# A change to a kernel

A Trainium2 kernel in raw Bass. Each change is traced through the code before it is run; then its result is given, and at the end why.

## The inputs

From the reference program:

~~~python
D_MODEL = 1024
BATCH = 1
SEQ = 256
DEPTH = 2
CTX_LEN = 256
GRID_W = 64
N_MIXERS = 2
FFN_DIM = 2816
N_FOURIER_GROUPS = 4
FOURIER_GROUP_DIM = D_MODEL // N_FOURIER_GROUPS
RET_HEADS = 4
RET_QK_DIM = D_MODEL // RET_HEADS
RET_V_DIM = 2 * D_MODEL // RET_HEADS
RET_QK_TOTAL = RET_HEADS * RET_QK_DIM
RET_V_TOTAL = RET_HEADS * RET_V_DIM
RET_IN_DIM = 2 * RET_QK_TOTAL + 2 * RET_V_TOTAL
RET_CHUNK = 128
ROPE_BASE = 10000.0
N_MOD = 9
NORM_EPS = 1e-6
N_FOURIER_LAYERS = (DEPTH + N_MIXERS - 1) // N_MIXERS
N_RET_LAYERS = DEPTH // N_MIXERS
D_FF = 2816
HG_DK = 128
HG_HEADS = D_MODEL // HG_DK
HG_DV = D_MODEL // HG_HEADS
HG_WK = HG_HEADS * HG_DK
HG_WV = HG_HEADS * HG_DV
HG_CHUNK = 64
ATT_PATTERNS = ((128, 1), (512, 4), (2048, 16))
ATT_GROUPS = 3
ATT_HEADS = 4
ATT_DH = 128
ATT_W = ATT_GROUPS * ATT_HEADS * ATT_DH
ATT_OUT = ATT_HEADS * ATT_DH
ROPE_THETA = 10000.0
EPS = 1e-6
P_IN = sum(SPLIT_SIZES)
_drawn_inputs = setup_inputs
def setup_inputs(seed=0):
    out = dict(first_inputs(seed))
    for name, value in second_inputs(seed + 1).items():
        if name != "x":
            out[name + "_2"] = value
    return out
def setup_inputs(seed=0):
    import zlib
    import numpy as np
    out = dict(_drawn_inputs(seed))
    spreads = {}
    factors = {'ada_b': 2.926,
     'norm_g': 4.055,
     'four_b': 8.0,
     'hgrn_lb_logits_2': 3.436,
     'attn_q_norm_2': 8.0,
     'attn_k_norm_2': 8.0}
    for name, (base, spread) in spreads.items():
        noise = np.random.default_rng([zlib.crc32(name.encode()), seed]).standard_normal(out[name].shape)
        drawn = base * np.exp(spread * noise) if base else spread * noise
        out[name] = __import__('jax').numpy.asarray(drawn.astype(out[name].dtype))
    for name, factor in factors.items():
        out[name] = (out[name] * factor).astype(out[name].dtype)
    return out
~~~

## The kernel

This version passes the check below. Parts that the changes do not touch are left out, as marked.

~~~python
from contextlib import ExitStack
import numpy as np
import concourse.bass as bass
from concourse import mybir
F32 = mybir.dt.float32
F32R = mybir.dt.float32r
I32 = mybir.dt.int32
ALU = mybir.AluOpType
ACT = mybir.ActivationFunctionType
AXX = mybir.AxisListType.X
ds = bass.ds
P = 128
D = 1024
DC = D // P
SEQ = 256
# ... lines 16 to 19 left out
SLOTS = 4
# ... lines 21 to 23 left out
HH = 8
AG, AH = 3, 4
# ... lines 26 to 29 left out
def constants():
# ... lines 31 to 49 left out
    amask = np.concatenate(parts, 1)
# ... lines 51 to 56 left out
def build(nc, A, out, stop=None):
# ... lines 58 to 60 left out
    def phase(name, units, ks, blocks):
        assert units % SLOTS == 0
        first = sum(p["rounds"] for p in phases.values())
        phases[name] = dict(name=name, first=first, rounds=units // SLOTS, ks=ks, blocks=blocks)
        order.append(name)
    def columns(w, k0, ks, c0, per_round=SLOTS):
# ... lines 67 to 74 left out
    def ffn_phases(tag, gate, up, down):
        c0 = 0
# ... lines 77 to 105 left out
        for n, units, c0 in (("hq", 8, 0), ("hf", 8, 8), ("att_qk", 24, 32), ("hi", 8, 16), ("att_v", 12, 56), ("hg", 8, 24)):
# ... lines 107 to 135 left out
    def mixer_order():
# ... lines 137 to 140 left out
        def put(u, *item):
            side[u].append(item)
        put(QK, "keys", 0)
        for lv in range(8):
            u = QK + 4 * lv
            put(u, "decay", lv)
            put(u + 1, "totals", lv)
            for half in range(2):
                put(u + 2 + half, "pairs", lv, half)
                put(u + 2 + half, "keep", lv, half)
        put(QK + 32, "decay", 8)
        put(QK + 34, "cross", 0)
        for half in range(2):
            put(QK + 35 + half, "values", half)
            put(QK + 35 + half, "squares", half)
        for c in range(24):
# ... lines 157 to 164 stand in the diff
        put(HG, "hsum", 0)
        put(HG, "hroot", 0)
        for j in range(4):
            put(HG + 2 + j, "hspread", j)
            put(HG + 9 + 2 * j, "hgate", j)
# ... lines 170 to 177 stand in the diff
            yield from items
    V_AB0, V_NG, V_C = 0, 72, 120
    V_AB1, V_CC, V_FIN, V_FB, V_N1, V_NM = 128, 200, 208, 216, 224, 240
    V_N2, V_LB, V_ON, V_QN, V_KN = 256, 272, 288, 304, 310
    for l in range(DEPTH):
        T2 = 2 * SEQ if l == 0 else SEQ
        ffn(f"a{l}0", 2 * SEQ, (l, 2), norm(2 * SEQ, None, (l, 0), "split"))
# ... lines 185 to 205 left out
    with ExitStack() as ctx:
# ... lines 207 to 213 left out
        ones = sb("ones", [P, P])
        vec = sb("vec", [P, 3 * P])
# ... lines 216 to 218 left out
        eps = sb("eps", [P, 1])
        silu_g = [sb(f"silu_g{p}", [P, 512]) for p in range(2)]
        square = sb("square", [P, 512])
# ... lines 222 to 287 left out
        g_d = at("g_d", [P, HH, SEQ], 56)
        g_a = [at(f"g_a{j}", [P, 2, 3, P], 64 + 3 * j) for j in range(4)]
        a_qk = at("a_qk", [P, 24, SEQ], 76)
        vfm = at("vfm", [P, 4, SEQ], 100)
        a_s = at("a_s", [P, 1152], 104)
        g_rr = at("g_rr", [P, SEQ], 109)
        amask = at("amask", [P, 1152], 110)
# ... lines 295 to 301 stand in the diff
        ob_hi = at("ob_hi", [P, AH, SEQ], 48, F32R)
        ob_lo = at("ob_lo", [P, AH, SEQ], 52, F32R)
        gates_a = at("gates_a", [P, DC, SEQ], 64)
        gates_b = at("gates_b", [P, DC, SEQ], 32)
        oa_lo = [at(f"oa_lo{i}", [P, 4, SEQ], (72, 100)[i], F32R) for i in range(2)]
        m_hi = at("m_hi", [P, DC, SEQ], 76, F32R)
        m_lo = at("m_lo", [P, DC, SEQ], 84, F32R)
        m_f = [at(f"m_f{p}", [P, SEQ], 92 + p) for p in range(2)]
        m_t = [at(f"m_t{p}", [P, SEQ], 94 + p) for p in range(2)]
        tok_out = at("tok_out", [P, 2, D], 24)
        a_v = [w[:, 0:AG, DC:KMAX, :] for w in w_f32]
# ... lines 313 to 315 left out
        bank = [ctx.enter_context(nc.psum_tensor(f"bank{i}", [P, 512], F32)) for i in range(8)]
# ... lines 317 to 319 left out
        mm_done = [sem(f"mm_done{s}") for s in range(SLOTS)]
        bank_free = [sem(f"bank_free{s}") for s in range(SLOTS)]
# ... lines 322 to 356 left out
        att = {k: sem(f"att_{k}") for k in ("vf", "vt", "v", "sq", "ss", "rt", "rr", "sp", "tk", "rope", "s", "mx",
                                            "ex", "rs", "p", "pt", "pte", "o", "ohi", "olo")}
        hg = {k: sem(f"hg_{k}") for k in ("d", "mm", "cp", "x", "xe", "o", "oe", "sq", "ss", "rt", "rr", "sp",
# ... lines 360 to 370 left out
        next_ks = {n: (phases[order[i + 1]]["ks"] if i + 1 < len(order) else None) for i, n in enumerate(order)}
# ... lines 372 to 391 left out
        def rounds(eng, name, body, unroll=False):
            ph = phases[name]
            n, first = ph["rounds"], ph["first"]
# ... lines 395 to 410 left out
        def _(sp):
            def row(dst_tile, dst_row, src):
                n = src.shape[0]
                sp.dma_start(rows[dst_row:dst_row + n, dst_tile, :], src).then_inc(in_sem, 16)
            r1 = lambda ap: ap.rearrange("(r p) -> r p", p=P)
            r2 = lambda ap: ap.rearrange("l (r p) -> (l r) p", p=P)
            sp.dma_start(ident[:], const["ident"]).then_inc(in_sem, 16)
# ... lines 418 to 431 left out
            sp.dma_start(lg[:], A["ret_decay"].rearrange("a b h -> a (b h)").to_broadcast([P, 8])).then_inc(lg_landed, 16)
            for n, (j, k) in enumerate(first_order):
# ... lines 434 to 437 left out
                sp.dma_start(ada_first[DC * j + k][:], ada_source(0, j, k)).then_inc(first_landed[DC * j + k], 16)
            def load(name):
                ph = phases[name]
                extra = ada_slots(name, 6)
                def iteration(it):
                    r = it + ph["first"]
                    for s in range(SLOTS):
                        if type(r) is not int or r:
                            sp.wait_ge(lo_done[s], r)
                        sp.dma_start(raw[s][:, 0:ph["ks"], :], ph["blocks"](it, s)).then_inc(landed[s], 16)
                        if extra and SLOTS * r + s in extra:
                            m, l, j, k = extra[SLOTS * r + s]
                            if m >= 2:
                                sp.wait_ge(ada_used[m % 2], m // 2)
                            else:
                                sp.wait_ge(first_cols, 1)
                            sp.dma_start(ada_w[m % 2][:], ada_source(l, j, k)).then_inc(ada_landed[m % 2], 16)
# ... lines 455 to 460 left out
            for name in order:
                load(name)
                if name == order[0]:
                    sp.dma_start(dft[:], const["dft"]).then_inc(trig_landed, 16)
                    sp.dma_start(rope1[:], const["rope1"]).then_inc(trig_landed, 16)
                    sp.dma_start(dist[:], const["dist"]).then_inc(trig_landed, 16)
            sp.wait_ge(out_ready, 4)
            sp.dma_start(out[0].rearrange("(t p) d -> p t d", p=P), tok_out[:]).then_inc(out_sem, 16)
            sp.wait_ge(out_sem, 16)
        @block.tensor
        def _(pe):
# ... lines 472 to 476 left out
            def slot_ready(s, r):
                pe.wait_ge(lo_done[s], r + 1)
                pe.wait_ge(bank_free[s], r + 1)
# ... lines 480 to 485 left out
            def linear(name, moving, T, ready=None, across=False):
                ph = phases[name]
                ks, start = ph["ks"], 0
                tokens = T if callable(T) else (lambda s: T)
                reduces = row_ends(name)
                def one(it, first=False):
# ... lines 492 to 505 left out
                    for s in range(SLOTS):
# ... lines 507 to 518 left out
                        mm.then_inc(mm_done[s], 1)
# ... lines 520 to 559 left out
            def root_sum(a):
# ... lines 561 to 563 left out
                if a["act_from"]:
                    pe.wait_ge(ss_done, a["ss"] + 1)
# ... lines 566 to 582 left out
            def do_first(a):
# ... lines 584 to 588 left out
                for half in range(2):
                    pe.wait_ge(bank_free[half], 1)
# ... lines 591 to 677 left out
            def do_mixer(a):
                l = a["l"]
                moving, ready = normed(a["norm"])
                attended = pair(ob_hi, ob_lo, SEQ)
                def unit(ph, it, s):
                    name = f"{ph}{l}"
                    p = phases[name]
                    if name == f"hq{l}" and it == 0:
                        if s == 0:
                            for k0, k1 in [(0, DC)]:
                                for s in range(SLOTS):
                                    if k0 == 0:
                                        slot_ready(s, p["first"])
# ... lines 691 to 695 left out
                                    if k1 == DC:
                                        mm.then_inc(mm_done[s], 1)
                        return
                    if ph == "br_b":
                        pe.wait_ge(att["olo"], AH * (l + 1))
                    slot_ready(s, p["first"] + it)
                    for k in range(p["ks"]):
                        mm = block_mm(s, k, p["ks"], SEQ, *(attended if ph == "br_b" else moving)(s, k))
                    mm.then_inc(mm_done[s], 1)
                def row_sum(row, last, b, sq, s_):
                    pe.matmul(bank[b][:, 0:SEQ], onehot[:, P - 1 - row:2 * P - 1 - row], sq, start=(row == 0),
                              stop=(row == last)).then_inc(s_, 1)
                def row_spread(row, b, e, rr):
                    return pe.matmul(bank[b][:, e * SEQ:(e + 1) * SEQ], ident[:, row:row + 1].to_broadcast([P, P]), rr,
                                     start=True, stop=True)
                def sum_(c):
                    if c == 0:
                        pe.wait_ge(onehot_ready, 1)
# ... lines 714 to 731 stand in the diff
                    pe.wait_ge(att["vf"], 4 * (n + 1))
                    bank6_free()
                    if i == 0:
                        pe.wait_ge(att["rt"], 2 * (l + 1))
                    for t in range(2):
                        for s in range(SLOTS):
                            mm = pe.transpose(bank[6 + t][:, s * P:(s + 1) * P], vfm[:, s, t * P:(t + 1) * P], ident[:])
                        mm.then_inc(att["vt"], 1)
                    turns[0] += 2
                def scores(hh):
                    n = AH * l + hh
                    if hh == 0:
# ... lines 744 to 748 left out
                    for g in range(AG):
                        q, kk = a_qk[:, 4 * g + hh, :], a_qk[:, 12 + 4 * g + hh, :]
                        mm = pe.matmul(bank[4][:, g * P:(g + 1) * P], q[:, 0:P], kk[:, 0:P], start=True, stop=True)
                    mm.then_inc(att["s"], 1)
                    for g in range(AG):
                        q, kk = a_qk[:, 4 * g + hh, :], a_qk[:, 12 + 4 * g + hh, :]
# ... lines 755 to 758 left out
                def turn_probs(hh):
                    n = AH * l + hh
# ... lines 761 to 769 left out
                def attend(hh):
# ... lines 771 to 783 left out
                def pairs(lv, half):
                    pe.wait_ge(hg["d"], 9 * l + lv + 1)
                    for b in (2 * half, 2 * half + 1):
                        if half or lv:
                            pe.wait_ge(hg["cp"], 32 * l + 4 * lv + b - 1)
                        elif l:
                            pe.wait_ge(att["pte"], 3 * AH * l)
# ... lines 791 to 818 left out
                def hsum(_):
                    pe.wait_ge(hg["oe"], 4 * l + 4)
                    pe.wait_ge(att["v"], turns[0])
                    for h in range(HH):
                        row_sum(h, HH - 1, 7, g_pr[:, h, :], hg["ss"])
                def hspread(j):
                    if j == 0:
                        pe.wait_ge(hg["rr"], l + 1)
# ... lines 827 to 829 left out
                    row_spread(2 * j + 1, 7, 1, g_rr[:]).then_inc(hg["sp"], 1)
                steps_ = dict(unit=unit, sum=sum_, spread=spread, turn=turn, scores=scores, turn_probs=turn_probs,
                              attend=attend, pairs=pairs, cross=cross, values=values, hsum=hsum, hspread=hspread)
# ... lines 833 to 852 left out
        def _(act):
            link = Link(act, links["act"])
            def split_hi(s, r, ks):
                if ks is None:
                    return
                act.wait_ge(landed[s], 16 * (r + 1))
                act.copy(whi[s][:, 0:ks, :], raw[s][:, 0:ks, :]).then_inc(hi_done[s], 1)
            def stream(name, evacuate=None):
                def body(r, ahead, it):
                    for s in range(SLOTS):
                        act.wait_ge(mm_done[s], r + 1)
# ... lines 864 to 869 left out
            act.activation(sil_c[:, :, 1], vec[:, V_CC:V_CC + DC], ACT.Silu).then_inc(silc, 1)
# ... lines 871 to 873 left out
            def do_first(a):
                split_hi(0, 0, DC)
                take_root(a)
                for half in range(2):
                    act.wait_ge(first_mm, half + 1)
                    act.copy(ada_rows[0:4, half * 512:(half + 1) * 512], bank[half][0:4, :]).then_inc(bank_free[half], 1)
# ... lines 880 to 887 left out
            def take_dft(g):
                for i in (4 * g, 4 * g + 1):
                    act.wait_ge(f_a, i + 1)
                    act.copy(four_a[:, i % 4, g, :], bank[4 + i % 3][:]).then_inc(f_ae, 1)
            def do_norm(a):
# ... lines 893 to 897 left out
                for k in range(DC):
                    for st in range(a["streams"]):
# ... lines 900 to 902 left out
                        if a["mode"] == "split2":
                            act.copy(xn2_hi[:, k, :], t2_full[:, k, :]).then_inc(xhi, 1)
# ... lines 905 to 907 left out
                        if a["mode"] == "plain":
                            act.activation(t_full[:, k, c], t_full[:, k, c], ACT.Identity, bias=shift).then_inc(plain, 1)
                        else:
                            act.activation(xn_hi[:, k, c], t_full[:, k, c], ACT.Identity, bias=shift).then_inc(xhi, 1)
# ... lines 912 to 915 left out
            def do_ffn(a):
                T = a["T"]
                for half in range(2):
                    q0, r0 = gu_rounds(a["f"], half), phases[f"{a['tag']}gu{half}"]["first"]
                    def gate(it, s, r):
                        if s % 2 == 0:
                            act.wait_ge(h_done[s // 2], it + (q0 + 1))
                            act.activation(silu_g[s // 2][:, 0:T], bank[s][:, 0:T], ACT.Silu).then_inc(bank_free[s], 1)
# ... lines 924 to 927 left out
            def do_fourier(a):
                take_dft(3)
                for j in range(16):
                    act.wait_ge(f_b, j + 1)
                    k, st = j // 2, j % 2
                    act.copy(xn_hi[:, k, st * SEQ:(st + 1) * SEQ], bank[4 + j % 4][:, 0:SEQ]).then_inc(f_hi, 1)
                stream("four")
            def do_retention(a):
                for h in range(RH):
# ... lines 937 to 940 left out
                    for c in range(2):
                        act.activation(r_m[:, 2 + c, :], dist[:], ACT.Exp, scale=lf, bias=lgb[:, 1 + c, h:h + 1])
                        e = act.activation(r_p[:, 2 + c, :], dist[:], ACT.Exp, scale=nlb, bias=lgb[:, 3 + c, h:h + 1])
                    e.then_inc(rt["expo"], 1)
                    def context_keys(it, s, r):
                        if s >= 2:
                            act.copy(r_k[:, s - 2, SEQ:512], bank[s][:, SEQ:512]).then_inc(rt["kctx"], 1)
                    stream(f"ret_qk{h}", context_keys)
                    def values(it, s, r):
# ... lines 950 to 952 left out
                        act.copy(r_vf[:, s, :], bank[s][:]).then_inc(rt["vf"], 1)
                        act.wait_ge(rt["vf"], 4 * h + s + 1)
                        act.nop().then_inc(bank_free[s], 1)
                    stream(f"ret_v{h}", values)
                    def gate(it, s, r):
                        if h and s == 0:
                            act.wait_ge(rt["z"], 2 * h)
                        act.activation(r_g[:, s, :], bank[s][:, 0:SEQ], ACT.Silu).then_inc(bank_free[s], 1)
                    stream(f"ret_g{h}", gate)
                    act.wait_ge(rt["var"], h + 1)
                    act.activation(rroot[:], mv[:, :, 1], ACT.Sqrt, bias=eps[:]).then_inc(rt["root"], 1)
                stream("ret_out")
            def do_mixer(a):
                l = a["l"]
                def take(dst, func):
                    def evacuate(s, k, r):
                        act.activation(dst[:, k, :], bank[s][:, 0:SEQ], func).then_inc(bank_free[s], 1)
                    return evacuate
                def take_qk(s, c, r):
# ... lines 972 to 978 stand in the diff
                        if s == 0 and n:
                            act.wait_ge(att["vt"], 2 * n)
                        act.copy(vfm[:, s, :], bank[s][:, 0:SEQ]).then_inc(att["vf"], 1)
                        act.wait_ge(att["vf"], 4 * n + s + 1)
                        act.nop().then_inc(bank_free[s], 1)
                    return evacuate
                def take_gates(s, k, r):
                    dst = gates_a[:, k, :] if k < DC else gates_b[:, k - DC, :]
                    act.activation(dst, bank[s][:, 0:SEQ], ACT.Sigmoid).then_inc(bank_free[s], 1)
                takes = dict(att_qk=take_qk, hi=take_values(0), att_v=take_values(2), hq=take(g_q, ACT.Silu),
                             hf=take(g_pr, ACT.Sigmoid), hg=take(g_g, ACT.Silu), gates=take_gates)
                def unit(ph, it, s):
                    p = phases[f"{ph}{l}"]
                    r = p["first"] + it
                    act.wait_ge(mm_done[s], r + 1)
                    if ph in takes:
                        takes[ph](s, SLOTS * it + s, r)
# ... lines 996 to 1002 stand in the diff
                    for t in range(2):
                        c = slice(0, 384) if t == 0 else slice(384, 1152)
                        act.activation(a_s[:, c], a_s[:, c], ACT.Exp, scale=float(P) ** -0.5, bias=smax[:, 1, t:t + 1],
                                       accum_out=ssum[:, t:t + 1]).then_inc(att["ex"], 1)
                def scale(hh):
                    act.wait_ge(att["rs"], AH * l + hh + 1)
                    act.wait_ge(att["ex"], 2 * (AH * l + hh + 1))
                    for t in range(2):
                        c = slice(0, 384) if t == 0 else slice(384, 1152)
                        act.activation(a_s[:, c], a_s[:, c], ACT.Copy, scale=ssum[:, t:t + 1]).then_inc(att["p"], 1)
                def turn(i):
                    n = 5 * l + i
                    for t in range(2):
                        act.wait_ge(att["vt"], 2 * n + t + 1)
                        dst = g_v(t, i) if i < 2 else a_v[t][:, i - 2, :, :]
                        act.copy(dst, bank[6 + t][:].rearrange("p (c e) -> p c e", c=4)).then_inc(att["v"], 1)
                def turn_probs(hh):
                    n = AH * l + hh
                    for i, (c0, c1) in enumerate(((0, 512), (512, 1024), (1024, 1152))):
                        act.wait_ge(att["pt"], 3 * n + i + 1)
                        act.copy(a_pt[:, c0:c1], bank[4 + i][:, 0:c1 - c0]).then_inc(att["pte"], 1)
                def attended(hh):
                    act.wait_ge(att["o"], AH * l + hh + 1)
                    act.copy(ob_hi[:, hh, :], bank[7][:, 0:SEQ]).then_inc(att["ohi"], 1)
                def cross(_):
                    for j in range(4):
                        act.wait_ge(hg["x"], 2 * l + j // 2 + 1)
                        act.copy(g_a[j][:, :, 1, :], bank[4 + j // 2][:].rearrange("p (h t) -> p h t", h=4)
                                 [:, 2 * (j % 2):2 * (j % 2) + 2, :]).then_inc(hg["xe"], 1)
                def squares(half):
                    for j in (2 * half, 2 * half + 1):
                        act.wait_ge(hg["o"], 4 * l + j + 1)
                        two = bank[4 + j % 2][:].rearrange("p (h t) -> p h t", h=2)
                        act.activation(g_pr[:, 2 * j:2 * j + 2, :], two, ACT.Square)
                        act.copy(g_d[:, 2 * j:2 * j + 2, :], two).then_inc(hg["oe"], 1)
                def hroot(_):
                    act.wait_ge(hg["ss"], HH * (l + 1))
                    act.activation(g_rr[:], bank[7][:, 0:SEQ], ACT.Sqrt, scale=1.0 / P, bias=eps[:]).then_inc(hg["rt"], 1)
                def hout(j):
                    act.wait_ge(hg["of"], 4 * l + j + 1)
                    act.copy(oa_hi[:, 2 * j:2 * j + 2, :], g_d[:, 2 * j:2 * j + 2, :]).then_inc(hg["ohi"], 1)
                steps_ = dict(unit=unit, root=root_, probs=probs, scale=scale, turn=turn, turn_probs=turn_probs,
                              attended=attended, cross=cross, squares=squares, hroot=hroot, hout=hout)
                for kind, *args in mixer_order():
# ... lines 1047 to 1060 stand in the diff
            for kind, a in steps:
                do[kind](a)
        @block.vector
        def _(dve):
            link = Link(dve, links["dve"])
            tt, stt, tsc = dve.tensor_tensor, dve.scalar_tensor_tensor, dve.tensor_scalar
            def split_lo(s, r, ks):
                if ks is None:
                    return
                dve.wait_ge(hi_done[s], r + 1)
                tt(wlo[s][:, 0:ks, :], raw[s][:, 0:ks, :], whi[s][:, 0:ks, :].bitcast(F32),
                   ALU.subtract).then_inc(lo_done[s], 1)
            def ada_unit(m, l, j, k):
                w, b = ada_w[m % 2], m % 2
                dve.wait_ge(ada_landed[b], 16 * (m // 2 + 1))
                if k:
                    dve.wait_ge(ada_sum, m)
                    dve.wait_ge(ada_used[1 - b], (m - 1) // 2 + 1)
                    stt(ada_acc[0][:], w[:], sil_c[:, k, 0:1], ada_acc[0][:], ALU.mult, ALU.add).then_inc(ada_sum, 1)
                    i = stt(ada_acc[1][:], w[:], sil_c[:, k, 1:2], ada_acc[1][:], ALU.mult, ALU.add)
# ... lines 1081 to 1084 left out
            def finish_row(l, j, cols):
                row = mod[:, l, j]
                bias = vec[:, (V_AB0, V_AB1)[l] + DC * j:(V_AB0, V_AB1)[l] + DC * (j + 1)]
                link(tt(row, cols, bias.unsqueeze(2).broadcast_to([P, DC, 2]), ALU.add))
# ... lines 1089 to 1095 left out
            def stream(name, evacuate=None, unroll=False):
                units, ends = ada_slots(name, 0), row_ends(name)
                def body(r, ahead, it):
                    for s in range(SLOTS):
                        dve.wait_ge(mm_done[s], r + 1)
# ... lines 1101 to 1111 left out
            dve.tensor_copy(vec[:, 0:2 * P + VEC3], bank[4][:, 0:2 * P + VEC3]).then_inc(vec_ready, 1)
            for s in (2, 3):
                dve.nop().then_inc(bank_free[s], 1)
# ... lines 1115 to 1122 left out
            def lower_bounds():
# ... lines 1124 to 1128 left out
                tt(lbt[:, 2, :], l1, lbt[:, 0, :], ALU.subtract).then_inc(lb_d, 1)
# ... lines 1130 to 1155 left out
            def take_root(a):
                tiles = a["T"] // P
                dve.wait_ge(rooted, a["n"] + 1)
                dve.reciprocal(rstd[:, 0:tiles], rstd[:, 0:tiles]).then_inc(rstd_done, 1)
            def do_norm(a):
# ... lines 1161 to 1184 left out
                for k in range(DC):
                    for st in range(a["streams"]):
# ... lines 1187 to 1192 left out
                        stt(t[:, k, c], xt[:, k, c], g, root[:, c], ALU.mult, ALU.mult).then_inc(t_done, 1)
# ... lines 1194 to 1199 left out
            def residual(xt, s, k, T, gate):
# ... lines 1201 to 1204 left out
                i.then_inc(bank_free[s], 1)
            def do_ffn(a):
                T = a["T"]
                for half in range(2):
                    def times_up(it, s, r):
                        if s % 2:
                            p = s // 2
                            dve.wait_ge(bank_free[s - 1], r + 2)
                            tt(silu_g[p][:, 0:T], silu_g[p][:, 0:T], bank[s][:, 0:T], ALU.mult).then_inc(bank_free[s], 1)
# ... lines 1214 to 1222 left out
            def do_fourier(a):
# ... lines 1224 to 1227 left out
                for j in range(16):
                    dve.wait_ge(f_hi, j + 1)
                    k, c = j // 2, slice((j % 2) * SEQ, (j % 2 + 1) * SEQ)
                    tt(xn_lo[:, k, c], bank[4 + j % 4][:, 0:SEQ], xn_hi[:, k, c].bitcast(F32),
                       ALU.subtract).then_inc(f_lo, 1)
                def add(it, s, r):
# ... lines 1234 to 1239 left out
                    tt(x[:, k, :], x[:, k, :], t_full[:, k, :], ALU.add).then_inc(bank_free[s], 1)
                stream("four", add, True)
            def do_retention(a):
                cos, sin = rope1[:, 0, :], rope1[:, 1, :]
                for h in range(RH):
# ... lines 1245 to 1250 left out
                    def rope(it, s, r):
                        if s % 2 == 0:
                            return
                        dst = (r_q if s == 1 else r_k)
                        b0, b1 = bank[s - 1][:, 0:SEQ], bank[s][:, 0:SEQ]
# ... lines 1256 to 1261 left out
                        tt(r_t[:, 2, :], b1, cos, ALU.mult).then_inc(bank_free[s], 1)
                        tt(r_t[:, 3, :], b0, sin, ALU.mult).then_inc(bank_free[s - 1], 1)
                        dve.wait_ge(bank_free[s - 1], r + 2)
                        tt(dst[:, 0, 0:SEQ], r_t[:, 0, :], r_t[:, 1, :], ALU.subtract)
                        tt(dst[:, 1, 0:SEQ], r_t[:, 2, :], r_t[:, 3, :], ALU.add).then_inc(rt["qk"], 1)
# ... lines 1267 to 1294 left out
                    for i in range(2):
                        tsc(r_yn[:, i, :], bank[4 + i][:], mv[:, i, 0:1], rroot[:, i:i + 1], ALU.subtract,
                            ALU.mult).then_inc(rt["yn"], 1)
                    g3 = phases[f"ret_g{h}"]["first"] + 2
                    for s in range(SLOTS):
                        dve.wait_ge(bank_free[s], g3)
# ... lines 1301 to 1304 left out
                def add(it, s, r):
                    if s % 2:
                        dve.wait_ge(bank_free[s - 1], r + 2)
                    residual(x, s, 2 * it + s // 2, SEQ, lambda k, st: mod[:, 1, 5, k, 0:1])
                stream("ret_out", add, True)
            def do_mixer(a):
                l = a["l"]
                dve.wait_ge(tab_sem, 48)
                def after_act(ph, it, s):
                    dve.wait_ge(bank_free[s], phases[f"{ph}{l}"]["first"] + it + 2)
                def unit(ph, it, s):
                    p = phases[f"{ph}{l}"]
                    r, k = p["first"] + it, SLOTS * it + s
                    dve.wait_ge(mm_done[s], r + 1)
                    if ph == "hf":
                        after_act(ph, it, s)
                        link(tsc(g_pr[:, k, :], g_pr[:, k, :], lb1[:, l, k:k + 1], lb[:, l, k:k + 1], ALU.mult, ALU.add))
                    if ph == "br_b":
                        after_act("gates", 2 + it, s)
                        tt(gates_b[:, k, :], bank[s][:, 0:SEQ], gates_b[:, k, :], ALU.mult).then_inc(bank_free[s], 1)
# ... lines 1325 to 1341 stand in the diff
                    for lo_, hi_ in ((0, 64), (64, 128)):
                        other = slice(64 - lo_, 128 - lo_)
                        link(tt(turned[lo_:hi_], a_qk[other, 2 * i:2 * i + 2, :],
                                rope2[other, 1, :].unsqueeze(1).broadcast_to([64, 2, SEQ]), ALU.mult))
                    link.after()
                    link(tt(two, two, cos.broadcast_to([P, 2, SEQ]), ALU.mult))
                    link.after()
                    tt(two, two, turned, ALU.add).then_inc(att["rope"], 1)
                def maxima(hh):
                    n = AH * l + hh
                    if n:
# ... lines 1353 to 1361 stand in the diff
                    link.after()
                    tsc(smax[:, 1, :], smax[:, 0, :], -float(P) ** -0.5, None, ALU.mult).then_inc(att["mx"], 1)
                def probs(hh):
                    dve.wait_ge(att["ex"], 2 * (AH * l + hh + 1))
                    dve.reciprocal(ssum[:], ssum[:]).then_inc(att["rs"], 1)
                def attended(hh):
                    dve.wait_ge(att["ohi"], AH * l + hh + 1)
                    tt(ob_lo[:, hh, :], bank[7][:, 0:SEQ], ob_hi[:, hh, :].bitcast(F32), ALU.subtract)\
                        .then_inc(att["olo"], 1)
                def keys(_):
# ... lines 1372 to 1375 left out
                    link(tsc(g_k[:], g_pr[:], -1.0, 1.0, ALU.mult, ALU.add))
# ... lines 1377 to 1419 left out
                def hroot(_):
                    dve.wait_ge(hg["rt"], l + 1)
                    dve.reciprocal(g_rr[:], g_rr[:]).then_inc(hg["rr"], 1)
                def hspread(j):
                    two = slice(2 * j, 2 * j + 2)
                    if j == 0:
                        dve.wait_ge(hg["oe"], 4 * l + 4)
                    dve.wait_ge(hg["sp"], 4 * l + j + 1)
                    tt(g_d[:, two, :], g_d[:, two, :],
                       bank[7][:].rearrange("p (h t) -> p h t", h=2), ALU.mult).then_inc(hg["hm"], 1)
                def hgate(j):
# ... lines 1431 to 1434 left out
                    for k in (2 * j, 2 * j + 1):
                        gain = V_ON + HH * l + k
                        i = stt(g_d[:, k, :], g_d[:, k, :], vec[:, gain:gain + 1], g_g[:, k, :], ALU.mult, ALU.mult)
                    i.then_inc(hg["of"], 1)
                def hout(j):
                    dve.wait_ge(hg["ohi"], 4 * l + j + 1)
                    tt(oa_lo[j // 2][:, 2 * (j % 2):2 * (j % 2) + 2, :], g_d[:, 2 * j:2 * j + 2, :],
                       oa_hi[:, 2 * j:2 * j + 2, :].bitcast(F32), ALU.subtract).then_inc(hg["olo"], 1)
                steps_ = dict(unit=unit, root=root_, rope=rope, maxima=maxima, probs=probs, attended=attended,
                              keys=keys, decay=decay, totals=totals, keep=keep, hroot=hroot, hspread=hspread,
                              hgate=hgate, hout=hout)
                for kind, *args in mixer_order():
# ... lines 1447 to 1465 stand in the diff
            for kind, a in steps:
                do[kind](a)
            for i in range(4):
                dve.wait_ge(out_t, i + 1)
                t, half = i // 2, i % 2
                dve.tensor_copy(tok_out[:, t, half * 512:(half + 1) * 512], bank[4 + i][:]).then_inc(out_ready, 1)
        @block.gpsimd
        def _(pool):
            link = Link(pool, links["pool"])
            tt = pool.tensor_tensor
            pool.memset(ones[:], 1.0)
            pool.memset(eps[:], EPS)
            for p in range(2):
                pool.nop().then_inc(h_done[p], 1)
            def do_norm(a):
# ... lines 1481 to 1485 left out
                for k in range(a["act_from"]):
                    pool.wait_ge(*chunk_ready(a["src"], k))
                    if k:
                        link.after()
                        link(tt(square[:, 0:T], xt[:, k, 0:T], xt[:, k, 0:T], ALU.mult))
                        link.after()
                        i = tt(sumsq[:, 0:T], sumsq[:, 0:T], square[:, 0:T], ALU.add)
# ... lines 1493 to 1497 left out
            def do_ffn(a):
                T = a["T"]
                hi, lo = (h2_hi, h2_lo) if a["mod"] is None else (h_hi, h_lo)
                if a["tag"] == "a11":
                    for k in range(DC):
                        pool.wait_ge(*chunk_ready("ret_out", k))
                    for dst, name in ((amask, "amask"), (rope2, "rope2"), (hmask, "hmask")):
                        pool.dma_start(dst[:], const[name]).then_inc(tab_sem, 16)
                for half in range(2):
                    ph = phases[f"{a['tag']}gu{half}"]
                    q0 = gu_rounds(a["f"], half)
                    with pool.Fori(0, ph["rounds"]) as it:
                        for p in range(2):
                            pool.wait_ge(bank_free[2 * p + 1], it + (ph["first"] + 2))
# ... lines 1512 to 1514 left out
                            tt(lo[:, ds(2 * it + p, 1), 0:T], full, hi[:, ds(2 * it + p, 1), 0:T].bitcast(F32),
                               ALU.subtract).then_inc(h_done[p], 1)
            def do_retention(a):
                for h in range(RH):
# ... lines 1519 to 1522 left out
                    tt(z_lo[:, c, :], r_z[:], z_hi[:, c, :].bitcast(F32), ALU.subtract).then_inc(rt["zlo"], 1)
# ... lines 1524 to 1553 left out
~~~

## The check

Each version is built for the chip and then run in the instruction-level simulator with its race detector on. The run must end, and the outputs must be finite and agree with the reference within bounds. A version can fail by a data race, a semaphore race, a deadlock, NaN or inf, wrong values, a read of memory that it has not written, or a refusal by the build. The simulator fills memory that was never written with NaN and refuses most reads of bytes that still belong to an earlier tile.

## Change 1, to the kernel above

~~~diff
--- before.py
+++ after.py
@@ -157,8 +157,9 @@
             put(QK + c + 2, "sum", c)
             if c % 12 == 11:
                 put(QK + c + 2, "root", c // 12)
-        for i, u in enumerate((32, 35, 38, 41, 43, 46, 49, 50, 53, 54, 57, 58)):
-            put(u, "spread", i)
+        for i, u in enumerate((21, 25, 29, 31, 33, 37, 44, 49, 51, 53, 55, 57)):
+            if i >= 6:
+                put(u, "spread", i)
             put(u, "rope", i)
         for n in range(5):
             put(HI + 4 * n + 4, "turn", n)
@@ -170,8 +171,8 @@
             put(HG + 10 + 2 * j, "hout", j)
         for hh in range(AH):
             u = HG + 2 + 5 * hh
-            for d, kind in ((0, "scores"), (0, "maxima"), (1, "probs"), (2, "scale"), (3, "turn_probs"), (4, "attend"),
-                            (4, "attended")):
+            for d, kind in ((0, "scores"), (0, "maxima"), (1, "probs"), (2, "scale"), (4, "turn_probs"), (5, "attend"),
+                            (5, "attended")):
                 put(u + d, kind, hh)
         for (ph, it, s), items in zip(units, side):
             yield "unit", ph, it, s
@@ -295,7 +296,8 @@
         rope2 = at("rope2", [P, 2, SEQ], 115)
         hmask = at("hmask", [P, 8, P], 117, I32)
         a_sq = [silu_g[s // 2][:, (s % 2) * SEQ:(s % 2 + 1) * SEQ] for s in range(SLOTS)]
-        a_rr = [square[:, u * SEQ:(u + 1) * SEQ] for u in range(2)]
+        a_rq = square[:, 0:24]
+        a_rr = square[:, SEQ:2 * SEQ]
         g_g = at("g_g", [P, HH, SEQ], 24)
         oa_hi = at("oa_hi", [P, HH, SEQ], 24, F32R)
         a_pt = at("a_pt", [P, 1152], 40)
@@ -714,18 +716,24 @@
                     if c == 12:
                         pe.wait_ge(att["rt"], 2 * l + 1)
                     pe.wait_ge(att["sq"], 24 * l + c + 1)
-                    row_sum(c % 12, 11, 7, a_sq[c % SLOTS], att["ss"])
-                spreads, turns = [12 * l], [10 * l]
+                    if c >= 12:
+                        row_sum(c % 12, 11, 7, a_sq[c % SLOTS], att["ss"])
+                        return
+                    for t in range(2):
+                        mm = pe.matmul(bank[7][:, 2 * c + t:2 * c + t + 1], a_sq[c % SLOTS][:, t * P:(t + 1) * P],
+                                       ones[:, 0:1], start=True, stop=True)
+                    mm.then_inc(att["ss"], 1)
+                spreads, turns = [6 * l], [10 * l]
                 def bank6_free():
                     if spreads[0]:
                         pe.wait_ge(att["tk"], spreads[0])
                     if turns[0]:
                         pe.wait_ge(att["v"], turns[0])
                 def spread(i):
-                    pe.wait_ge(att["rr"], 2 * l + i // 6 + 1)
+                    pe.wait_ge(att["rr"], 2 * (l + 1))
                     bank6_free()
-                    row_spread(2 * i % 12, 6, 0, a_rr[i // 6])
-                    row_spread(2 * i % 12 + 1, 6, 1, a_rr[i // 6]).then_inc(att["sp"], 1)
+                    row_spread(2 * i % 12, 6, 0, a_rr)
+                    row_spread(2 * i % 12 + 1, 6, 1, a_rr).then_inc(att["sp"], 1)
                     spreads[0] += 1
                 def turn(i):
                     n = 5 * l + i
@@ -972,7 +980,12 @@
                     if 24 * l + c >= SLOTS:
                         act.wait_ge(att["ss"], 24 * l + c - SLOTS + 1)
                     act.activation(a_sq[s], bank[s][:, 0:SEQ], ACT.Square).then_inc(att["sq"], 1)
-                    act.copy(a_qk[:, c, :], bank[s][:, 0:SEQ]).then_inc(bank_free[s], 1)
+                    if c < 12:
+                        gain = V_QN + AG * l + c // AH
+                        act.activation(a_qk[:, c, :], bank[s][:, 0:SEQ], ACT.Copy, scale=vec[:, gain:gain + 1])\
+                            .then_inc(bank_free[s], 1)
+                    else:
+                        act.copy(a_qk[:, c, :], bank[s][:, 0:SEQ]).then_inc(bank_free[s], 1)
                 def take_values(n0):
                     def evacuate(s, c, r):
                         n = 5 * l + n0 + c // SLOTS
@@ -996,7 +1009,8 @@
                     split_hi(s, r + 1, p["ks"] if it + 1 < p["rounds"] else next_ks[p["name"]])
                 def root_(u):
                     act.wait_ge(att["ss"], 24 * l + 12 * (u + 1))
-                    act.activation(a_rr[u], bank[7][:, 0:SEQ], ACT.Sqrt, scale=1.0 / P, bias=eps[:])\
+                    dst = (a_rq, a_rr)[u]
+                    act.activation(dst, bank[7][:, 0:(24, SEQ)[u]], ACT.Sqrt, scale=1.0 / P, bias=eps[:])\
                         .then_inc(att["rt"], 1)
                 def probs(hh):
                     act.wait_ge(att["mx"], AH * l + hh + 1)
@@ -1047,14 +1061,13 @@
                     if kind in steps_:
                         steps_[kind](*args)
                 p = phases[f"br_a{l}"]
-                for it in range(p["rounds"]):
+                for k in range(DC):
+                    it, s = divmod(k, SLOTS)
                     r = p["first"] + it
-                    for s in range(SLOTS):
-                        act.wait_ge(mm_done[s], r + 1)
-                        split_hi(s, r + 1, p["ks"] if it + 1 < p["rounds"] else next_ks[p["name"]])
-                        k = SLOTS * it + s
-                        act.wait_ge(hg["mf"], DC * l + k + 1)
-                        act.copy(m_hi[:, k, :], m_f[k % 2][:]).then_inc(hg["mhi"], 1)
+                    act.wait_ge(hg["mf"], DC * l + k + 1)
+                    act.copy(m_hi[:, k, :], m_f[k % 2][:]).then_inc(hg["mhi"], 1)
+                    act.wait_ge(mm_done[s], r + 1)
+                    split_hi(s, r + 1, p["ks"] if it + 1 < p["rounds"] else next_ks[p["name"]])
                 stream(f"wout{l}")
             do = dict(first=do_first, norm=do_norm, ffn=do_ffn, fourier=do_fourier,
                       retention=do_retention, mixer=do_mixer)
@@ -1325,17 +1338,19 @@
                     split_lo(s, r + 1, p["ks"] if it + 1 < p["rounds"] else next_ks[p["name"]])
                 def root_(u):
                     dve.wait_ge(att["rt"], 2 * l + u + 1)
-                    dve.reciprocal(a_rr[u], a_rr[u]).then_inc(att["rr"], 1)
+                    dst = (a_rq, a_rr)[u]
+                    dve.reciprocal(dst, dst).then_inc(att["rr"], 1)
                 cos = rope2[:, 0, :].unsqueeze(1)
                 def rope(i):
                     n, two, g = 12 * l + i, a_qk[:, 2 * i:2 * i + 2, :], (2 * i % 12) // 4
-                    gain = (V_QN if i < 6 else V_KN) + AG * l + g
                     for c in (2 * i, 2 * i + 1):
                         after_act("att_qk", c // SLOTS, c % SLOTS)
-                    dve.wait_ge(att["sp"], n + 1)
-                    stt(two, two, vec[:, gain:gain + 1], bank[6][:].rearrange("p (c t) -> p c t", c=2), ALU.mult,
-                        ALU.mult).then_inc(att["tk"], 1)
-                    dve.wait_ge(att["tk"], n + 1)
+                    if i >= 6:
+                        gain = V_KN + AG * l + g
+                        dve.wait_ge(att["sp"], n - 6 * (l + 1) + 1)
+                        stt(two, two, vec[:, gain:gain + 1], bank[6][:].rearrange("p (c t) -> p c t", c=2), ALU.mult,
+                            ALU.mult).then_inc(att["tk"], 1)
+                        dve.wait_ge(att["tk"], n - 6 * (l + 1) + 1)
                     if i:
                         dve.wait_ge(att["rope"], n)
                     turned = a_s[:, 0:512].rearrange("p (c t) -> p c t", c=2)
@@ -1353,9 +1368,17 @@
                         dve.wait_ge(att["pt"], 3 * n)
                     if hh == 0:
                         dve.wait_ge(att["rope"], 12 * (l + 1))
-                    for i, (c0, c1, b) in enumerate(((0, 384, 4), (384, 896, 5), (896, 1152, 6))):
-                        dve.wait_ge(att["s"], 3 * n + i + 1)
-                        link(tt(a_s[:, c0:c1], bank[b][:, 0:c1 - c0], amask[:, c0:c1], ALU.add))
+                        dve.wait_ge(att["rr"], 2 * l + 1)
+                    for t in range(2):
+                        for g in range(AG):
+                            n_k = P * (t + 1)
+                            b = 4 if t == 0 else 5 + g // 2
+                            c0, b0 = (P * g, P * g) if t == 0 else (384 + SEQ * g, SEQ * (g % 2))
+                            if g == 0 or (t and g == 2):
+                                dve.wait_ge(att["s"], 3 * n + b - 3)
+                            r = 2 * (AH * g + hh) + t
+                            link(stt(a_s[:, c0:c0 + n_k], bank[b][:, b0:b0 + n_k], a_rq[:, r:r + 1],
+                                     amask[:, c0:c0 + n_k], ALU.mult, ALU.add))
                     link.after()
                     dve.tensor_reduce(smax[:, 0, 0:1], a_s[:, 0:384], AXX, ALU.max)
                     link(dve.tensor_reduce(smax[:, 0, 1:2], a_s[:, 384:1152], AXX, ALU.max))
@@ -1447,19 +1470,26 @@
                     if kind in steps_:
                         steps_[kind](*args)
                 p = phases[f"br_a{l}"]
-                for it in range(p["rounds"]):
+                def low_weights(k):
+                    it, s = divmod(k, SLOTS)
+                    split_lo(s, p["first"] + it + 1, p["ks"] if it + 1 < p["rounds"] else next_ks[p["name"]])
+                def low_merged(k):
+                    dve.wait_ge(hg["mhi"], DC * l + k + 1)
+                    tt(m_lo[:, k, :], m_f[k % 2][:], m_hi[:, k, :].bitcast(F32), ALU.subtract).then_inc(hg["mlo"], 1)
+                for k in range(DC):
+                    it, s = divmod(k, SLOTS)
                     r = p["first"] + it
-                    for s in range(SLOTS):
-                        k = SLOTS * it + s
-                        n = DC * l + k
-                        dve.wait_ge(mm_done[s], r + 1)
-                        tt(m_t[k % 2][:], bank[s][:, 0:SEQ], gates_a[:, k, :], ALU.mult).then_inc(bank_free[s], 1)
-                        split_lo(s, r + 1, p["ks"] if it + 1 < p["rounds"] else next_ks[p["name"]])
-                        dve.wait_ge(bank_free[s], r + 2)
-                        tt(m_f[k % 2][:], m_t[k % 2][:], gates_b[:, k, :], ALU.add).then_inc(hg["mf"], 1)
-                        dve.wait_ge(hg["mhi"], n + 1)
-                        tt(m_lo[:, k, :], m_f[k % 2][:], m_hi[:, k, :].bitcast(F32), ALU.subtract)\
-                            .then_inc(hg["mlo"], 1)
+                    dve.wait_ge(mm_done[s], r + 1)
+                    tt(m_t[k % 2][:], bank[s][:, 0:SEQ], gates_a[:, k, :], ALU.mult).then_inc(bank_free[s], 1)
+                    dve.wait_ge(bank_free[s], r + 2)
+                    tt(m_f[k % 2][:], m_t[k % 2][:], gates_b[:, k, :], ALU.add).then_inc(hg["mf"], 1)
+                    if k == DC - 1:
+                        low_merged(k)
+                    if k:
+                        low_weights(k - 1)
+                    if k < DC - 1:
+                        low_merged(k)
+                low_weights(DC - 1)
                 stream(f"wout{l}", lambda it, s, r: residual(x2, s, SLOTS * it + s, SEQ, lambda k, st: 1.0), True)
             do = dict(first=do_first, norm=do_norm, ffn=do_ffn, fourier=do_fourier,
                       retention=do_retention, mixer=do_mixer)
~~~

### Trace

1. The hunks, in order.
 - Schedule: `rope` moves to units 21…57. `spread` is kept only for i ≥ 6. `turn_probs`, `attend` and `attended` move one unit later.
 - `a_rq = square[:, 0:24]` and `a_rr = square[:, 256:512]` replace the two-entry list.
 - PE `sum_`: query chunks write columns 2c, 2c+1 of bank 7. `spreads` starts at 6l, and `spread` waits `rr` 2(l+1).
 - ACT `take_qk`: the query gain goes into the copy out of PSUM.
 - ACT and DVE `root_`: destination `a_rq` or `a_rr`, width 24 or 256.
 - ACT `br_a` loop: the `m_hi` copy now precedes `split_hi`.
 - DVE `rope`: the norm step remains only for keys; `sp` and `tk` are renumbered.
 - DVE `maxima`: six `stt` instructions with a scalar from `a_rq`.
 - DVE `br_a` loop: `split_lo` is delayed by one unit.

2. Unit numbers. hq is 0–7, hf 8–15, att_qk 16–39 (QK = 16), hi 40–47 (HI = 40), att_v 48–59, hg 60–67 (HG = 60). `sum c` sits at 18+c, root 0 at 29 and root 1 at 41. The last `attend` is at 60+2+15+5 = 82. The `br_b` wait `att["olo"], AH * (l + 1)` needs `attended(3)`. Gates take 16 units if their evacuation is read from `gates_a` and `gates_b`, so 68–83, and br_b would start at 84. The phase list for those units is left out, but 82 falls before 84.

3. Query sums. Is the layout right? `a_sq[:, t*P:(t+1)*P]` as stationary operand has features on partitions and 128 tokens as columns, and `ones[:, 0:1]` is the moving operand. The result is [128 tokens, 1]. c = 0 gives columns 0 and 1; c = 5 gives 10 and 11; c = 11 gives 22 and 23. That is 24 columns, matching `a_rq` and `bank[7][:, 0:24]`.

4. Does `start=True` on each column destroy earlier ones? The Trainium skill's PSUM page says `first_mm` clears bits over the bank but leaves the data. Nothing accumulates among these columns, so they survive. The key sums open with row 0 at c = 12, after `att["rt"], 2 * l + 1`, when ACT has finished reading the 24 columns.

5. Counts. Each c increments `ss` once, on the second matmul; the TensorE page states that matmuls complete in program order, so the first of the pair is covered. Root 0 waits 24l+12 and root 1 waits 24l+24. ACT reuses `a_sq[s]` after `ss` 24l+c−3, which covers the sum four chunks back. `ones` is memset by Pool at the start, and a whole chain of norms using Pool's work precedes the mixer.

6. Query gain. `V_QN + AG * l + c // AH`: c = 0 gives group 0, c = 5 group 1, c = 11 group 2. The old index was (2i%12)//4, the same group for both chunks. Copy with a [P,1] scale already appears in `scale`, so the operand form is established here. The `bank_free` increment stays on the later ACT read of the bank.

7. Does deferring the query root change the mathematics? Rope mixes features of one token, and 1/root is one number per token, so it commutes with rope and with the score product. Scores have query tokens on partitions (`q[:, 0:P]` stationary), so a [P,1] scalar applies to the correct axis. For head hh, group g, half t the column is 2(4g+hh)+t, which is 2c+t for chunk c = 4g+hh. The mask is added after scaling, as before.

8. `maxima` slices. t = 0: `a_s` at 0, 128, 256 from bank 4. t = 1: `a_s` at 384 and 640 from bank 5 columns 0 and 256, then 896 from bank 6 column 0. These tile the former ranges 384–896 and 896–1152. Waits: b = 4 gives 3n+1, b = 5 gives 3n+2, b = 6 gives 3n+3, as before. Each `stt` has one PSUM tensor, one SBUF tensor and one SBUF scalar, all from partition 0. `rr` 2l+1 orders the reciprocal before the scalar is read. `link.after()` still precedes the reductions.

9. Could `a_rq` be overwritten before the last `maxima` at unit 77? Writers of `square` shown are Pool's `do_norm` and ACT's `root_`. Pool's next norm waits `chunk_ready` on its source, downstream of the wout residual, hence of `mx`, `ohi` and `olo`. `a_rr` starts at column 256, clear of 0–23. Layer 1's root 0 follows another norm.

10. Key spreads. i = 6 at l = 0: PE waits `rr` 2, set by DVE at unit 41, and spreads rows 0 and 1. DVE waits `sp` ≥ 6−6+1 = 1 and then `tk` ≥ 1. i = 11 waits 6. Layer 1: n = 18 gives 18−12+1 = 7, and `spreads` starts at 6. At unit 44 spread 6 is queued before turn 0; turn 0 waits `tk` 1, which DVE reaches in its unit 44. Spread 7 at 49 waits `tk` 1 and `v` 4, both from earlier units. No cycle.

11. Earlier ropes. i = 0 at 21 needs chunks 0 and 1 (units 16, 17); i = 5 at 37 needs up to chunk 11 (unit 27); i = 6 at 44 needs chunk 13 (unit 29). `after_act` guards each pair. Their scratch `a_s[:, 0:512]` is used from unit 21 instead of 32. Other tiles at offset 104 would be in omitted lines. The hgrn decay steps ran on both sides of unit 32 already.

12. Later attention steps. At unit 67 the order is `attend(0)`, `attended(0)`, then `scores(1)`, `maxima(1)`, since hh = 0 is put first. PE's `attend` issues before `scores(1)`; ACT's `turn_probs(0)` copies ran at 66. DVE's `attended(0)` waits only on ACT and PE work queued ahead. hspread's last bank 7 use is at 65.

13. `br_a`, DVE and ACT. k = 0: DVE sets `mf`; ACT copies `m_hi` and splits slot 0; DVE does `low_merged(0)`. k = 1: `low_weights(0)` needs ACT's split at k = 0, then `low_merged(1)`. k = 7: `low_merged(7)`, `low_weights(6)`, then `low_weights(7)`. `m_f[k % 2]` is rewritten two iterations after `low_merged(k-2)` waited on `mhi`, so ACT's read is finished.

14. Can the delay deadlock? At k = 4 DVE waits for PE's slot 0 in round 1 before it runs `low_weights(3)`. PE's slot 0 needs only `low_weights(0)`, done at k = 1, provided `linear` checks slots one at a time in a later round. That body is partly omitted; the printed `slot_ready(s, r)` is per slot and `mm_done[s]` is incremented inside the `for s` loop, so the printed lines show no cycle. `wlo[s]` is rewritten only after that slot's `mm_done`.

15. No fault follows from the printed lines. The riskiest new access is the long-lived `a_rq` read in `maxima`, closed by `dve.wait_ge(att["rr"], 2 * l + 1)` and by the norm's `chunk_ready` wait. The residual doubts are the omitted `linear` order in step 14 and the scratch overlay in step 11. The forecast is that the check passes.

Verdict before the run: it passes the check (chance of passing: 86 in 100).

### Result

The version deadlocked.

~~~text
DeadlockException: Deadlock detected!
simulate(): machine quiescent with 8 timeline(s) still parked — deadlock:
  Core 0: DVE waits for ACT, ACT waits for PE, PE waits for DVE.
  The program has branches, so an instruction said to be still to come may never run.
  Core 0: DVE is stuck at I-27854 (TensorTensor, kernel.py:1084): hi_done0 (Sem104) is 105 and must be >= 106. ACT I-23291 (TensorCopy, kernel.py:867) would add 1, but comes 2 instructions after I-23287, where ACT is stuck; 65 more instructions would add to it.
  Core 0: ACT is stuck at I-23287 (TensorCopy, kernel.py:994): att_vt (Sem196) is 0 and must be >= 2. PE I-13794 (Matmult, kernel.py:746) would add 1, but comes 4 instructions after I-13790, where PE is stuck; 19 more instructions would add to it.
  Core 0: PE is stuck at I-13790 (EventSemaphore, just before kernel.py:746): att_tk (Sem203) is 0 and must be >= 1. DVE I-27862 (TensorScalarPtr, kernel.py:1351) would add 1, but comes 5 instructions after I-27854, where DVE is stuck; 11 more instructions would add to it.
  Core 0: SP is stuck at I-30793 (FusedRegOps, just before kernel.py:449): lo_done0 (Sem108) is 105 and must be >= 106. DVE I-27854 (TensorTensor, kernel.py:1084) would add 1, but DVE is stuck at it; 65 more instructions would add to it.
  Core 0: PL is stuck at I-30341 (TensorTensor, kernel.py:1524): bank_free0 (Sem116) is 105 and must be >= 120. ACT I-23289 (EventSemaphore, just before kernel.py:867) would add 1, but comes 1 instruction after I
~~~

## Trying a fix

The message closes a ring inside unit 44, layer 0. ACT's `take_values` opens `hi` round 1 and waits `att_vt` 2, before its `split_hi`. PE would supply that in `turn(0)`, but the change queued `spread(6)` in the same unit, so `bank6_free` waits `att_tk` 1. DVE adds that in `rope(6)`, after its own unit 44, whose `split_lo` waits `hi_done0` 106 from ACT. Step 10 missed DVE's need of ACT before `rope`. Pool's line is cut. One repair is to have every spread before a turn consumed by DVE before the turn's unit. Turns sit at 44, 48, 52, 56, 60; only 44 in the new list collides. Unit 43 held a spread before, and follows root 1 at 41; removing the bank 6 wait would race.

~~~diff
--- before.py
+++ after.py
@@ -158,5 +158,5 @@
             if c % 12 == 11:
                 put(QK + c + 2, "root", c // 12)
-        for i, u in enumerate((21, 25, 29, 31, 33, 37, 44, 49, 51, 53, 55, 57)):
+        for i, u in enumerate((21, 25, 29, 31, 33, 37, 43, 49, 51, 53, 55, 57)):
             if i >= 6:
                 put(u, "spread", i)
~~~

At unit 43 DVE runs `rope(6)` before its unit 44, so `att_tk` reaches 1 and `turn(0)` proceeds. Chunk 13 and both roots are ready by 41, and all counts stay. Spreads 7 to 11 each fall between turns. The unexercised part remains: the `a_rq` scalars in `maxima`, the later attention steps and the reordered `br_a` loops, with `linear` partly left out. Their printed waits recount without a cycle, so a second fault is possible but unlikely. Chance of passing: 86 in 100.

The patched version passed the check.

The patch cures the fault: with `rope(6)` queued ahead of DVE's unit 44, the check passes, including the later `maxima` and `br_a` hunks that the first run never reached. No run tested a hunk alone, and the patched version was not run on a chip. It adds no wait and keeps the whole change; only one pair sits a unit earlier. By the printed waits, unit 45 would also break the ring.

## Why change 1 failed

The deciding rule comes from the code: every queue yields the unit before its side items, so a side item cannot run before its own unit's waits on that queue. Before the change no spread shared a unit with a turn; the nearest to turn 0 at unit 44 were at 43 and 46.

A chip would likely hang too (not run): the Trainium skill's hang page lists an unsatisfiable set of semaphore waits as a usual cause.

The trace in hindsight. Step 10 went wrong. It met the exact place: "turn 0 waits `tk` 1, which DVE reaches in its unit 44", and ended "No cycle." It assumed DVE reaches `rope(6)` without checking what DVE's unit 44 waits for first.

Three printed facts would have shown the cycle. DVE's `unit` ends in `split_lo`, which waits `hi_done[s]`. ACT's `unit` calls `takes[ph]` before `split_hi`. `take_values` opens with `if s == 0 and n: act.wait_ge(att["vt"], 2 * n)`, and no step opened that wait.

Step 15 inherited the error, calling `a_rq` the riskiest access and listing steps 14 and 11 as the doubts; the moved schedule entry 44 carried the fault. Step 9 also left a writer of `square` out of its list: DVE's `root_` writes the reciprocal in place with `dve.reciprocal(dst, dst)`; this played no part in the deadlock. The failing run stopped at unit 44, so the `maxima` and `br_a` code of steps 8, 13 and 14 was first run in the patched version, which passed.

To carry over. When a side task is moved to another unit of a schedule shared by several queues, list for each queue the unit's own waits that precede the task, and check that none needs a step which waits on that task's increment. Here a `spread`/`rope` pair must not be queued ahead of a `turn` in the same unit when that unit's ACT copy awaits the turn's `vt`.
